# A change to a kernel

A Trainium2 kernel in raw Bass. Each change is traced through the code before it is run; then its result is given, and at the end why.

## The inputs

From the reference program:

~~~python
D_MODEL = 1024
BATCH = 1
SEQ = 512
DEPTH = 1
D_MIX = D_MODEL
D_HGRN = D_MIX // 2
HGRN_HEAD_DIM = 128
HGRN_HEADS = D_HGRN // HGRN_HEAD_DIM
HGRN_CHUNK = 64
D_ATTN = D_MIX - D_HGRN
ATTN_HEAD_DIM = 64
ATTN_HEADS = D_ATTN // ATTN_HEAD_DIM
DILATED_PATTERNS = ((128, 1), (512, 4), (2048, 16))
D_IN_PROJ = 4 * D_HGRN + 3 * D_ATTN
N_EXPERTS = 32
TOP_K = 4
D_EXPERT = D_MODEL
SWIGLU_ALPHA = 1.702
SWIGLU_LIMIT = 7.0
MOE_BLOCK = 128
NORM_EPS = 1e-6
kernel_name = 'hymba_hgrn2_dilated_moe_block'
_drawn_inputs = setup_inputs
def setup_inputs(seed: int = 0) -> dict:
    key = jax.random.key(seed)
    ks = jax.random.split(key, 16)
    f32 = jnp.float32
    nrm = lambda k, shape, scale: jax.random.normal(k, shape, f32) * scale
    return {
        'x': jax.random.normal(ks[0], (BATCH, SEQ, D_MODEL), f32),
        'norm1_g': 1.0 + nrm(ks[1], (DEPTH, D_MODEL), 0.02),
        'w_in': nrm(ks[2], (DEPTH, D_MODEL, D_IN_PROJ), D_MODEL ** -0.5),
        'hgrn_lb_logits': nrm(ks[3], (DEPTH + 1, D_HGRN), 0.5),
        'hgrn_norm_g': 1.0 + nrm(ks[4], (DEPTH, D_HGRN), 0.02),
        'attn_norm_g': 1.0 + nrm(ks[5], (DEPTH, D_ATTN), 0.02),
        'w_out': nrm(ks[6], (DEPTH, D_MIX, D_MODEL), D_MIX ** -0.5),
        'norm2_g': 1.0 + nrm(ks[7], (DEPTH, D_MODEL), 0.02),
        'router_w': nrm(ks[8], (DEPTH, D_MODEL, N_EXPERTS), D_MODEL ** -0.5),
        'router_b': nrm(ks[9], (DEPTH, N_EXPERTS), 0.01),
        'w_up': nrm(ks[10], (DEPTH, N_EXPERTS, D_MODEL, 2 * D_EXPERT), D_MODEL ** -0.5),
        'b_up': nrm(ks[11], (DEPTH, N_EXPERTS, 2 * D_EXPERT), 0.01),
        'w_down': nrm(ks[12], (DEPTH, N_EXPERTS, D_EXPERT, D_MODEL), D_EXPERT ** -0.5),
        'b_down': nrm(ks[13], (DEPTH, N_EXPERTS, D_MODEL), 0.01),
        'final_norm_g': 1.0 + nrm(ks[14], (D_MODEL,), 0.02),
    }
def setup_inputs(seed=0):
    import zlib
    import numpy as np
    out = dict(_drawn_inputs(seed))
    spreads = {}
    factors = {'hgrn_norm_g': 3.163, 'b_up': 8.0, 'b_down': 8.0, 'final_norm_g': 2.872}
    for name, (base, spread) in spreads.items():
        noise = np.random.default_rng([zlib.crc32(name.encode()), seed]).standard_normal(out[name].shape)
        drawn = base * np.exp(spread * noise) if base else spread * noise
        out[name] = __import__('jax').numpy.asarray(drawn.astype(out[name].dtype))
    for name, factor in factors.items():
        out[name] = (out[name] * factor).astype(out[name].dtype)
    return out
~~~

## The kernel

This version passes the check below. Parts that the changes do not touch are left out, as marked.

~~~python
import math
from contextlib import ExitStack
import numpy as np
import concourse.bass as bass
from concourse import mybir
F32 = mybir.dt.float32
F32R = mybir.dt.float32r
I32 = mybir.dt.int32
ALU = mybir.AluOpType
ACT = mybir.ActivationFunctionType
AX = mybir.AxisListType
P = 128
SEQ = 512
TT = SEQ // P
D = 1024
DK = D // P
# ... lines 17 to 22 left out
NE = 32
# ... lines 24 to 30 left out
MAXX = 16
# ... lines 32 to 34 left out
UPC = DK
DNC = DK // 2
NC = UPC + DNC
PH = P // 2
PAIRS = (NE - 4) // 2
SMALLS = (NE - 2) // 2
def shape_constants():
    p = np.arange(P)[:, None]
    f = np.arange(P)[None, :]
    cols = {}
# ... lines 45 to 49 left out
    for delta in range(TT - 1, -1, -1):
        d = P * delta + p - f
        count = np.zeros((P, P))
# ... lines 53 to 69 left out
def hybrid_moe_block(nc, x, norm1_g, w_in, lb_logits, hgrn_g, attn_g, w_out, norm2_g, router_w,
# ... lines 71 to 78 left out
    with ctx:
# ... lines 80 to 92 left out
        def cst(name):
            a, b = where[name]
            return C[:, a:b]
        ident, ones = cst("ident"), cst("ones")
# ... lines 97 to 104 left out
        CNT = at("counts_i", [P, 2 * MAXX + 8], I32)
# ... lines 106 to 122 left out
        AQ = at("aq_T", [P, 4, SEQ])
        AK = at("ak_T", [P, 4, SEQ])
        AV = at("av_rows", [P, TT, HALF])
# ... lines 126 to 184 left out
        BSU = at("bias_sel_up", [64, P], F32R)
        BSD = at("bias_sel_down", [64, P], F32R)
        BSU2 = at("bias_sel_up_half", [64, P], F32R)
        BSD2 = at("bias_sel_down_half", [64, P], F32R)
        ID = at("expert_ids", [P, NE + 1], I32)
        ES = at("bias_row_at", [64, NE + 1])
# ... lines 191 to 208 left out
        PS = ctx.enter_context(nc.psum_tensor("psum", [P, 8, 512], F32))
# ... lines 210 to 280 left out
        Yflat = PS[:, 4:6, :].rearrange("p b f -> p (b f)")
        raw_landed = [S(f"raw_landed{s}") for s in range(RAW)]
        wh_ready, wl_ready, chunk_used = S("wh_ready"), S("wl_ready"), S("chunk_used")
# ... lines 284 to 287 left out
        xh_ready, ah_ready, bsu_ready, bsd_ready = S("xh_ready"), S("ah_ready"), S("bsu_ready"), S("bsd_ready")
# ... lines 289 to 291 left out
        order_ready, ids_ready = S("order_ready"), S("ids_ready")
        class Chunks:
            def __init__(self, reg, mul, off):
                self.reg, self.mul, self.off = reg, mul, off
            def count(self, n, extra=0):
                return self.reg * self.mul + (self.off + n + extra)
# ... lines 298 to 301 left out
            def starts(self, n):
                return self.off + n if self.mul == 0 else NC + n
        CHUNKS = [("up", c) for c in range(UPC)] + [("down", c) for c in range(DNC)]
        FIRST = Chunks(0, 0, 0)
        SECOND = Chunks(0, 0, UPC)
        END = Chunks(0, 0, UPC + NC * (NE - 1))
        THIRD = Chunks(0, 0, UPC + NC)
        LAST = Chunks(0, 0, UPC + NC * (NE - 2))
        def big_chunks(i):
            return Chunks(i, 2 * NC, UPC + 2 * NC)
        def small_chunks(i):
            return Chunks(i, 2 * NC, UPC + 3 * NC)
        def over_chunks(j):
            return Chunks(j, NC, NC * NE)
        SEL0, SEL1, X0, TURNS, X1 = range(5)
        def use_a(e):
            return e * 2 + 5
        def use_x(e):
            return e * 2 + 2
        OVER = use_x(NE) + 2
        block = ctx.enter_context(nc.Block())
        @block.sync
        def _(sp):
            xv = x.rearrange("(t p) d -> p t d", p=P)
            for i in range(TT):
                sp.dma_start(X[:, i, :], xv[:, i, :]).then_inc(S(f"x_in{i}"), 16)
            sp.dma_start(C[:, :], consts).then_inc(S("c_in"), 16)
            sp.dma_start(vec_rows[0:8, :], norm1_g.rearrange("o (k p) -> (o k) p", p=P)).then_inc(S("vec_in"), 16)
            sp.dma_start(vec_rows[8:16, :], lb_logits.rearrange("r (k p) -> (r k) p", p=P)).then_inc(S("vec_in"), 16)
            sp.dma_start(vec_rows[16:20, :], hgrn_g.rearrange("o (k p) -> (o k) p", p=P)).then_inc(S("vec_in"), 16)
            sp.dma_start(vec_rows[20:24, :], attn_g.rearrange("o (k p) -> (o k) p", p=P)).then_inc(S("vec_in"), 16)
            sp.dma_start(rb_row[0:1, :], router_b).then_inc(S("rb_in"), 16)
            for c in range(4 * len(GORDER)):
                if c == 2:
                    sp.wait_ge(S("zero_rows"), 1)
                    sp.dma_start(acc_dram[SEQ:SEQ + P, :], ZR[:, :]).then_inc(S("zeros_out"), 16)
                    sp.dma_start(normed_dram[SEQ:SEQ + P, :], ZR[:, :]).then_inc(S("zeros_out"), 16)
# ... lines 339 to 350 left out
            def load(q, n, m, e):
                kind, c = CHUNKS[n]
                if q.starts(m) >= RAW:
                    sp.wait_ge(chunk_used, q.count(m, 1 - RAW))
                if kind == "up":
                    src = w_up[bass.ds(e, 1), c * P:(c + 1) * P, :].rearrange("e p n -> p (e n)")
                    dst = raw[q.slot(m, RAW)][:, :]
                else:
                    src = w_down[bass.ds(e, 1), 2 * c * P:2 * (c + 1) * P, :].rearrange("e (p t) n -> p (e t n)", t=2)
                    dst = raw[q.slot(m, RAW)][:, :]
                sp.dma_start(dst, src).then_inc(raw_landed[q.slot(m, RAW)], 16)
            def step(q, e_up, e_down, first=0):
                for n in range(first, NC):
                    e = e_up if n < UPC else e_down
                    if e is not None:
                        load(q, n, n if e_up is not None else n - UPC, e)
            freed(sp, "o", HH - 1)
            for n in range(6):
                load(FIRST, n, n, 0)
# ... lines 370 to 375 left out
            load(FIRST, 6, 6, 0)
            load(FIRST, 7, 7, 0)
# ... lines 378 to 389 left out
            def expert_at(n):
                return sp.value_load(ID[0:1, bass.ds(n, 1)], min_val=0, max_val=NE - 1)
            sp.wait_ge(ids_ready, 1)
# ... lines 393 to 398 left out
            e30, e31 = expert_at(NE - 2), expert_at(NE - 1)
# ... lines 400 to 403 left out
            with sp.Fori(0, MAXX) as j:
                with sp.If(nx > j):
                    ex = sp.value_load(CNT[0:1, bass.ds(j + MAXX, 1)], min_val=0, max_val=NE - 1)
# ... lines 407 to 417 left out
        def _(pool):
            pool.memset(warm[:, 0:1], 1.0).then_inc(S("warm"), 1)
            pool.memset(ZR[:, :], 0.0).then_inc(S("zero_rows"), 1)
            def gather(g, col, x_before, rows=P):
# ... lines 422 to 425 left out
                pool.tensor_copy(IDXG[:, 0:1], row_t[:, bass.ds(col, 1)]).then_inc(idxg_ready, 1)
# ... lines 427 to 430 left out
            def scatter(q, col, rows=P):
                pool.tensor_copy(IDXS[:, 0:1], row_t[:, bass.ds(col, 1)]).then_inc(idxs_ready, 1)
# ... lines 433 to 435 left out
                pool.indirect_dma_start(acc_dram, bass.IndirectOffsetOnAxis(IDXS[0:rows, 0:1], 0), Y[0:rows, :], None,
                                        compute_op=ALU.add).then_inc(acc_added, 16)
                pool.wait_ge(acc_added, (q + 1) * 16)
                pool.sem_inc(blocks_added, 1)
            def expert_at(n):
                return pool.value_load(ID[0:1, bass.ds(n, 1)], min_val=0, max_val=NE)
# ... lines 442 to 449 left out
            pool.wait_ge(ids_ready, 1)
# ... lines 451 to 472 left out
        def hgrn_exps(act, h):
# ... lines 474 to 480 left out
            act.activation(KE[:, b, :], DD[:, :], ACT.Exp, scale=-1.0).then_inc(S("exps"), 1)
# ... lines 482 to 485 left out
        def _(act):
# ... lines 487 to 495 left out
            for i in range(TT // 2):
                act.wait_ge(S("r1"), 1)
                act.activation(XN[:, i, :], X[:, i, :], ACT.Copy, scale=r1[:, i:i + 1]).then_inc(S("xn"), 1)
            def w_high(c):
# ... lines 500 to 502 left out
                act.activation(WPH[:, c % 4, :, :], WPR[:, c % 2, :, :], ACT.Copy).then_inc(S("w_in_high"), 1)
# ... lines 504 to 506 left out
            for k in range(DK):
                full(act, "hT", k)
                act.activation(HX[:, k, :], bank("hT", k), ACT.Copy, scale=g1c[:, k:k + 1]).then_inc(S("h_high"), 1)
# ... lines 510 to 517 left out
            for h in range(HH):
                full(act, "q", h)
                act.activation(Q[:, h, :], bank("q", h), ACT.Copy).then_inc(free_sem("q", h), 1)
# ... lines 521 to 525 left out
            for j in range(4):
                full(act, "v", j)
                act.activation(V[:, j, :], bank("v", j), ACT.Copy).then_inc(free_sem("v", j), 1)
            for c in range(12, 16):
                w_high(c)
            def projected(h, j):
# ... lines 532 to 535 left out
                else:
                    buf = {"aq": AQ, "ak": AK, "av": AV}[g]
                    act.activation(buf[:, j, :], bank(g, j), ACT.Copy).then_inc(free_sem(g, j), 1)
# ... lines 539 to 575 left out
            for j in range(4):
                full(act, "oT", j)
                act.activation(HT[:, 4 + j, :], bank("oT", j), ACT.Copy, scale=agc[:, j:j + 1]
                               ).then_inc(free_sem("oT", j), 1)
            for i in range(TT + 1):
# ... lines 581 to 586 left out
                if i:
# ... lines 588 to 590 left out
                    act.activation(H2T[:, (i - 1) % 2, 4:8, :], bank("h2T", i - 1, 1).rearrange("p (k m) -> p k m", m=P),
                                   ACT.Copy).then_inc(free_sem("h2T", i - 1, 1), 1)
# ... lines 593 to 595 left out
            def cast(q, n, m):
                act.wait_ge(raw_landed[q.slot(m, RAW)], (q.turn(m, RAW) + 1) * 16)
                if q.starts(m) >= SPL:
                    act.wait_ge(chunk_used, q.count(m, 1 - SPL))
                act.activation(wh[:, q.slot(m, SPL), :], raw[q.slot(m, RAW)][:, :], ACT.Copy).then_inc(wh_ready, 1)
            def x_high(use, rows=P):
                act.wait_ge(t_full, use + 1)
                act.activation(xh[:, :, 0:rows], T[:, :, 0:rows], ACT.Copy).then_inc(xh_ready, 1)
            def a_high(use, rows=P):
                act.wait_ge(t_full, use + 1)
                act.activation(ah[:, :, 0:rows], T[:, :, 0:rows], ACT.Copy, scale=1.0 / ALPHA).then_inc(ah_ready, 1)
            def up_low_rows(q, up_chunks_end):
                act.wait_ge(chunk_used, up_chunks_end)
                act.wait_ge(a_ready, q)
                act.activation(FU[PH:P, :], U[PH:P, :, :].rearrange("p b f -> p (b f)"), ACT.Copy).then_inc(u_half, 1)
            def down_low_rows(q, down_chunks_end):
                act.wait_ge(chunk_used, down_chunks_end)
                act.wait_ge(blocks_added, q + 1)
                act.activation(FY[PH:P, :], Yflat[PH:P, :], ACT.Copy).then_inc(y_half, 1)
            def silu(q, up_chunks_end):
                act.wait_ge(chunk_used, up_chunks_end)
                if not isinstance(q, int) or q:
                    act.wait_ge(a_ready, q)
                act.activation(LN[:, :], Uflat[:, :, 1], ACT.Copy, bias=1.0).then_inc(lin_ready, 1)
                act.activation(SG[:, :], Uflat[:, :, 0], ACT.Silu, scale=ALPHA).then_inc(u_free, 1)
            def silu_half(fold):
                act.wait_ge(u_folded, fold + 1)
                act.activation(LN[0:PH, :], Uflat[0:PH, :, 1], ACT.Copy, bias=1.0).then_inc(lin_ready, 1)
                act.activation(SG[0:PH, :], Uflat[0:PH, :, 0], ACT.Silu, scale=ALPHA).then_inc(u_free, 1)
            def gated(q, column, rows=P):
                act.wait_ge(y_full, q + 1)
                act.wait_ge(blocks_added, q + 1)
# ... lines 628 to 657 stand in the diff
            x_high(X0)
# ... lines 659 to 687 stand in the diff
                    silu(j + NE, q.count(UPC - 1, 1))
                    a_high(j * 3 + (OVER + 2))
                    for n in range(UPC, NC):
                        cast(q, n, n)
                    gated(j + NE, 0)
            for i in range(TT):
                act.wait_ge(S(f"xf_in{i}"), 16)
                act.activation(YF[:, i, :], XF[:, i, :], ACT.Square, accum_out=ss1[:, i:i + 1]).then_inc(S("ssf"), 1)
# ... lines 696 to 698 left out
        def _(dve):
# ... lines 700 to 704 left out
            def mean_eps(dst, src, n):
                dve.tensor_scalar(dst, src, 1.0 / n, EPS, ALU.mult, ALU.add).then_inc(S("mean_eps"), 1)
            roots = [0]
            def refined(r, mean, tmp):
# ... lines 709 to 713 left out
                return dve.scalar_tensor_tensor(r, tmp, 1.5, r, ALU.add, ALU.mult)
# ... lines 715 to 745 left out
            for h in range(HH):
                freed(dve, "f", h)
                link(dve.tensor_scalar(F[:, h, :], F[:, h, :], oml[:, h:h + 1], lb[:, h:h + 1], ALU.mult, ALU.add))
                dve.tensor_scalar(K[:, h, :], F[:, h, :], -1.0, 1.0, ALU.mult, ALU.add).then_inc(S("f_ready"), 1)
# ... lines 750 to 771 left out
            def scaled(h):
# ... lines 773 to 776 left out
                for buf, by in ((QE, Q), (KE, K), (KD, K), (QB, Q)):
                    dve.tensor_tensor(buf[:, b, :], buf[:, b, :], by[:, h, :], ALU.mult).then_inc(S("qk_scaled"), 1)
# ... lines 779 to 782 left out
            for h in range(HH):
# ... lines 784 to 822 left out
                dve.tensor_scalar(RM[:, :], bank("ss", h), 1.0 / P, EPS, ALU.mult, ALU.add).then_inc(free_sem("ss", h), 1)
# ... lines 824 to 914 left out
            link(dve.tensor_tensor_scan(LG[:, 4, :], cst("tile_go"), LG[:, 3, :], 0.0, ALU.mult, ALU.add))
            link(dve.tensor_reduce(rt[:, 0, :], lgv(2), AX.X, ALU.add))
            link(dve.tensor_scalar(rt[:, 0, :], rt[:, 0, :], -1.0, float(TOPK), ALU.mult, ALU.add))
            link(dve.tensor_tensor(lgv(4), lgv(4), spread(rt[:, 0, :], NE), ALU.is_le))
            link(dve.tensor_tensor(LG[:, 3, :], LG[:, 3, :], LG[:, 4, :], ALU.mult))
            link(dve.tensor_tensor(LG[:, 2, :], LG[:, 2, :], LG[:, 3, :], ALU.add))
# ... lines 921 to 924 left out
            link(dve.tensor_reduce(rt[:, 1, :], lgv(1), AX.X, ALU.add))
# ... lines 926 to 930 left out
            link(dve.scalar_tensor_tensor(LG[:, 5, :], bank("pos")[:, 0:TT * NE], 1.0, LG[:, 2, :], ALU.add, ALU.mult))
            link(dve.tensor_copy(counts, bank("pos")[:, TT * NE:TT * NE + NE]))
            link(dve.tensor_scalar(pos_t[:, :, 0:NE], lgv(5), -1.0, None, ALU.add))
            link(dve.tensor_tensor(vals_t[:, :, 0:NE, 0:1].rearrange("p t e o -> p t (e o)"), spread(cst("tok"), NE), pos_t[:, :, 0:NE], ALU.subtract))
            dve.wait_ge(S("rows_out"), 32 * TT)
            full(dve, "pos")
            dve.tensor_copy(CNT[:, 2:3], bank("pos")[:, 0:1]).then_inc(S("front_done"), 1)
            def order_experts():
                link(dve.scalar_tensor_tensor(key_row, counts, float(NE), cst("iota")[:, 0:NE], ALU.mult, ALU.subtract))
                link(dve.tensor_copy(twice[0:NE, :].rearrange("p (a e) -> p a e", a=2), ident[0:NE, 0:NE].unsqueeze(1).broadcast_to([NE, 2, NE])))
                link(dve.tensor_tensor(diag[0:NE, :], key_row[0:NE, :], ident[0:NE, 0:NE], ALU.mult))
                link(dve.tensor_reduce(key_col, diag[0:NE, :], AX.X, ALU.add))
                link(dve.tensor_scalar(diag[0:NE, 2:NE], key_row[0:NE, 2:NE], key_col, None, ALU.is_gt))
                link(dve.tensor_reduce(rank, diag[0:NE, 2:NE], AX.X, ALU.add))
                link(dve.tensor_scalar(is_small, rank, float(SMALLS), cst("free")[0:NE, 0:1], ALU.is_ge, ALU.mult))
                link(dve.tensor_scalar(place, rank, 2.0, 3.0, ALU.mult, ALU.add))
                link(dve.scalar_tensor_tensor(place, is_small, -float(2 * SMALLS + 1), place, ALU.mult, ALU.add))
                link(dve.tensor_scalar(place, place, cst("free")[0:NE, 0:1], cst("free")[0:NE, 1:2], ALU.mult, ALU.add))
                link(dve.tensor_scalar(perm[0:NE, :], cst("iota")[0:NE, 0:NE + 1], place, None, ALU.is_equal))
                dve.tensor_scalar(diag[0:NE, :], ident[0:NE, 0:NE], is_small, None, ALU.mult).then_inc(order_ready, 1)
                link(dve.tensor_scalar(BSU2[:, PH:P], ones[0:64, 0:PH], 0.0, None, ALU.mult))
                link(dve.tensor_scalar(BSD2[:, PH:P], ones[0:64, 0:PH], 0.0, None, ALU.mult))
                link(dve.tensor_copy(FM[PH:P, 0:PH], ident[PH:P, PH:P]))
                link(dve.tensor_copy(FM[PH:P, PH:P], ident[PH:P, 0:PH]))
# ... lines 955 to 963 stand in the diff
                link(dve.scalar_tensor_tensor(cnt, small_row[:, :], float(PH), counts, ALU.mult, ALU.add))
                link(dve.tensor_scalar(ext, cnt, float(P), None, ALU.is_gt))
                for k in range(2, TT + 1):
                    link(dve.scalar_tensor_tensor(ext, cnt, float(k * P), ext, ALU.is_gt, ALU.add))
                link(dve.tensor_tensor_scan(last, ones[:, 0:NE], ext, 0.0, ALU.mult, ALU.add))
                before, ends = items[:, 0, :, :], items[:, 1, :, :]
                lasts = last.unsqueeze(1).broadcast_to([P, MAXX, NE])
                link(dve.tensor_tensor(before, lasts, spread(cst("item"), NE), ALU.is_le))
                link(dve.tensor_reduce(itf[:, :], before, AX.X, ALU.add))
                link(dve.tensor_tensor(ends, before, lasts, ALU.mult))
                link(dve.tensor_reduce(block_off[:, :], ends, AX.X, ALU.max))
                link(dve.scalar_tensor_tensor(block_off[:, :], block_off[:, :], -1.0, cst("item"), ALU.add, ALU.subtract))
                link(dve.tensor_scalar(block_off[:, :], block_off[:, :], -float(P), None, ALU.mult))
                experts = cst("iota")[:, 0:NE].unsqueeze(1).broadcast_to([P, MAXX, NE])
                link(dve.tensor_tensor(before, experts, spread(itf[:, :], NE), ALU.is_equal))
                link(dve.tensor_tensor(before, before, small_row[:, :].unsqueeze(1).broadcast_to([P, MAXX, NE]), ALU.mult))
                link(dve.tensor_reduce(itf2[:, :], before, AX.X, ALU.add))
                link(dve.scalar_tensor_tensor(block_off[:, :], itf2[:, :], float(PH), block_off[:, :], ALU.mult, ALU.subtract))
                place_of, over_of = itw[:, 1:1 + TT, :], itw[:, 1 + TT:1 + 2 * TT, :]
                smalls = small_row[:, :].unsqueeze(1).broadcast_to([P, TT, NE])
                link(dve.scalar_tensor_tensor(place_of, smalls, float(PH), pos_t[:, :, 0:NE], ALU.mult, ALU.add))
                link(dve.tensor_scalar(over_of, place_of, float(P), None, ALU.is_ge))
                for k in range(2, TT + 1):
                    link(dve.scalar_tensor_tensor(over_of, place_of, float(k * P), over_of, ALU.is_ge, ALU.add))
                link(dve.scalar_tensor_tensor(place_of, over_of, -float(P), place_of, ALU.mult, ALU.add))
                link(dve.tensor_tensor(vals_t[:, :, 0:NE, 0:1].rearrange("p t e o -> p t (e o)"), spread(cst("tok"), NE), place_of, ALU.subtract))
                link(dve.tensor_copy(CNT[:, MAXX:2 * MAXX], itf[:, :]))
                link(dve.tensor_copy(CNT[:, 0:1], last[:, NE - 1:NE]))
                dve.tensor_copy(CNT[:, 1:2], last[:, NE - 1:NE]).then_inc(S("items_ready"), 1)
            def make_sel(col, offset=None):
                for i in range(TT):
                    p_col = pos_t[:, i, bass.ds(col, 1)]
                    if offset is None:
                        ins = dve.tensor_scalar(SEL[:, i, :], cst("iota"), p_col, None, ALU.is_equal)
                    else:
                        ins = dve.tensor_scalar(SEL[:, i, :], cst("iota"), p_col, offset, ALU.subtract, ALU.is_equal)
                    ins.then_inc(sel_ready, 1)
            def slot_rows(use, col):
                dve.wait_ge(t_full, use + 1)
                dve.tensor_tensor(row_t[:, bass.ds(col, 1)], Tflat[:, 0:1], cst("dump_row")[:, 0:1], ALU.add
                                  ).then_inc(slot_ready, 1)
                dve.tensor_copy(gate_t[:, bass.ds(col, 1)], Tflat[:, 1:2]).then_inc(t_free, 1)
            def turn_values():
                sel, pos = LG[:, 2, :], LG[:, 7, :]
                link(dve.tensor_scalar(pos, LG[:, 5, :], -1.0, None, ALU.add))
                link(dve.tensor_tensor_scan(LG[:, 4, :], cst("tile_go"), sel, 0.0, ALU.mult, ALU.add))
                link(dve.tensor_tensor(LG[:, 4, :], LG[:, 4, :], sel, ALU.mult))
                grid = TW.rearrange("p k t e -> p k (t e)")
                turn = cst("iota")[:, 1:1 + TOPK].unsqueeze(2).broadcast_to([P, TOPK, TT * NE])
# ... lines 1013 to 1018 left out
                link(dve.tensor_reduce(turn_pos, TP.rearrange("p k t e -> p (k t) e"), AX.X, ALU.add))
            def turn_sels():
                dve.tensor_tensor(TA.rearrange("p k t m -> p (k t) m"), cst("iota").unsqueeze(1).broadcast_to([P, TOPK * TT, P]),
                                  spread(turn_pos, P), ALU.is_equal).then_inc(S("turn_sels"), 1)
            def turn_rows():
                dve.wait_ge(t_full, TURNS + 1)
                rows = Tflat[:, 0:2 * NE].rearrange("p (e two) -> p e two", two=2)
                dump = cst("dump_row")[:, 0:1]
                dve.tensor_copy(row_t[:, NE:NE + 2], dump.broadcast_to([P, 2]))
                dve.tensor_scalar(row_t[:, 2:NE], rows[:, 2:NE, 0], dump, None, ALU.add).then_inc(turns_ready, 1)
                dve.tensor_copy(gate_t[:, 2:NE], rows[:, 2:NE, 1]).then_inc(t_free, 1)
            def split(q, m):
                dve.wait_ge(wh_ready, q.count(m, 1))
                dve.tensor_tensor(wl[q.slot(m, RAW)][:, :], raw[q.slot(m, RAW)][:, :],
                                  wh[:, q.slot(m, SPL), :].bitcast(F32), ALU.subtract).then_inc(wl_ready, 1)
            def x_low(g):
                dve.wait_ge(xh_ready, g + 1)
                dve.tensor_tensor(xl[:, :, :].rearrange("p k m -> p (k m)"), Tflat,
                                  xh[:, :, :].rearrange("p k m -> p (k m)").bitcast(F32), ALU.subtract).then_inc(t_free, 1)
            def x_low_half(g):
                dve.wait_ge(xh_ready, g + 1)
                dve.tensor_tensor(xh[:, :, PH:P], T[:, :, 0:PH], xh[:, :, 0:PH].bitcast(F32), ALU.subtract).then_inc(t_free, 1)
            def a_low(q):
                dve.wait_ge(ah_ready, q + 1)
                dve.scalar_tensor_tensor(al[:, :, :].rearrange("p k m -> p (k m)"), Tflat, 1.0 / ALPHA,
                                         ah[:, :, :].rearrange("p k m -> p (k m)").bitcast(F32), ALU.mult, ALU.subtract
                                         ).then_inc(t_free, 1)
            def a_low_half(q):
                dve.wait_ge(ah_ready, q + 1)
                dve.scalar_tensor_tensor(ah[:, :, PH:P], T[:, :, 0:PH], 1.0 / ALPHA, ah[:, :, 0:PH].bitcast(F32),
                                         ALU.mult, ALU.subtract).then_inc(t_free, 1)
            def bias_row(buf, row, done, cols=P):
# ... lines 1051 to 1092 stand in the diff
            make_sel(1)
            order_experts()
            split(FIRST, 0)
            ordered()
            slot_rows(SEL1, 1)
            split(FIRST, 1)
            split(FIRST, 2)
            x_low(0)
            split(FIRST, 3)
            turn_values()
            turn_sels()
            for n in range(4, UPC):
# ... lines 1105 to 1125 stand in the diff
                with dve.If(nx > j):
                    ex = dve.value_load(CNT[0:1, bass.ds(j + MAXX, 1)], min_val=0, max_val=NE - 1)
                    q = over_chunks(j)
# ... lines 1129 to 1136 stand in the diff
                    swiglu(j + NE)
                    a_low(j + NE)
                    for n in range(UPC, NC):
                        split(q, n)
            dve.wait_ge(S("gf_in"), 16)
            for i in range(TT):
                dve.wait_ge(S("ssf"), i + 1)
                mean_eps(ss1[:, i:i + 1], ss1[:, i:i + 1], D)
                link(refined(r1[:, i:i + 1], ss1[:, i:i + 1], rtmp[:, 0:1]))
# ... lines 1146 to 1148 left out
        def _(pe):
# ... lines 1150 to 1170 left out
            def project(g, j):
# ... lines 1172 to 1175 left out
                for k in range(DK):
                    if c == 0:
                        freed(pe, "hT", k)
                    for h_part, w_part in ((HL, WPH), (HX, WPH), (HX, WPL)):
                        if rows:
                            ins = pe.matmul(blocks_of(o), h_part[:, k, j * P:(j + 1) * P], w_part[:, :, k, :],
                                            start=(k == 0 and h_part is HL), stop=(k == DK - 1 and w_part is WPL))
                        else:
                            ins = pe.matmul(o, w_part[:, j, k, :], h_part[:, k, :],
                                            start=(k == 0 and h_part is HL), stop=(k == DK - 1 and w_part is WPL))
# ... lines 1186 to 1216 left out
            def hgrn_outputs(h):
# ... lines 1218 to 1233 left out
                pe.matmul(o, ones, SQ[:, :], start=True, stop=True).then_inc(full_sem("ss", h), 1)
# ... lines 1235 to 1344 left out
            def order():
# ... lines 1346 to 1348 left out
                pe.matmul(Yflat[:, 128:128 + NE], ones[0:NE, :], diag[0:NE, :], start=True, stop=True).then_inc(S("order_full"), 1)
# ... lines 1350 to 1357 left out
            def a_transposed(q, use, rows=P):
                pe.wait_ge(a_ready, q + 1)
                pe.wait_ge(t_free, use)
                if rows < P:
                    pe.sem_inc(S("half_turns"), 1)
                for k in range(DK):
                    at_k = k // 2 * 2 * P + k % 2
                    ins = pe.transpose(T[:, k, 0:rows], GL[0:rows, at_k:at_k + 2 * P - 1:2], ident[0:rows, 0:rows])
                ins.then_inc(t_full, 1)
# ... lines 1367 to 1376 left out
            def up(p, sel=None):
                pe.wait_ge(bsu_ready, p + 1)
                pe.wait_ge(t_free, use_x(p) + 1)
                if not isinstance(p, int) or p:
                    pe.wait_ge(u_free, p)
                for j in range(4):
                    pe.matmul(U[:, j, :], (BSU if sel is None else sel)[:, :], bias_hl[:, j * 512:(j + 1) * 512], start=True, stop=False)
            def up_chunk(q, c):
                pe.wait_ge(wl_ready, q.count(c, 1))
                s = q.slot(c, SPL)
                products(U, passes(xh[:, c, :], xl[:, c, :], wh[:, s, :], wl[q.slot(c, RAW)][:, :]), NF, last=(c == UPC - 1)).then_inc(chunk_used, 1)
            def up_chunk_half(q, c):
                pe.wait_ge(wl_ready, q.count(c, 1))
                s = q.slot(c, SPL)
                products(U, half_passes(xh[:, c, :], wh[:, s, :], wl[q.slot(c, RAW)][:, :]), NF, last=(c == UPC - 1)).then_inc(chunk_used, 1)
            def up_fold(fold):
                pe.wait_ge(u_half, fold + 1)
                for j in range(4):
                    ins = pe.matmul(U[:, j, :], FM[PH:P, :], FU[PH:P, j * 512:(j + 1) * 512], start=False, stop=True, skip_group_check=True)
                ins.then_inc(u_folded, 1)
            def down(p, a_use):
                pe.wait_ge(t_free, a_use + 1)
                if not isinstance(p, int) or p:
                    pe.wait_ge(y_ready, p)
            def down_chunk(q, m, c):
                pe.wait_ge(wl_ready, q.count(m, 1))
                s = q.slot(m, SPL)
                for t in range(2):
                    k, w = 2 * c + t, slice(t * D, (t + 1) * D)
                    ins = products(Yp, passes(ah[:, k, :], al[:, k, :], wh[:, s, w], wl[q.slot(m, RAW)][:, w]), D, first=(k == 0))
                ins.then_inc(chunk_used, 1)
            def down_bias(p):
                pe.wait_ge(bsd_ready, p + 1)
                for j in range(2):
                    ins = pe.matmul(Yp[:, j, :], BSD[:, :], bias_hl[:, NF + j * 512:NF + (j + 1) * 512], start=False, stop=True)
                ins.then_inc(y_full, 1)
            def down_bias_half(p):
                pe.wait_ge(bsd_ready, p + 1)
                for j in range(2):
                    pe.matmul(Yp[:, j, :], BSD2[:, :], bias_hl[:, NF + j * 512:NF + (j + 1) * 512], start=True, stop=False)
            def down_chunk_half(q, m, c):
                pe.wait_ge(wl_ready, q.count(m, 1))
                s = q.slot(m, SPL)
                for t in range(2):
                    k, w = 2 * c + t, slice(t * D, (t + 1) * D)
                    ins = products(Yp, half_passes(ah[:, k, :], wh[:, s, w], wl[q.slot(m, RAW)][:, w]), D, last=(k == DK - 1))
                ins.then_inc(chunk_used, 1)
            def down_fold(fold):
                pe.wait_ge(y_half, fold + 1)
                for j in range(2):
                    ins = pe.matmul(Yp[:, j, :], FM[PH:P, :], FY[PH:P, j * 512:(j + 1) * 512], start=False, stop=True, skip_group_check=True)
                ins.then_inc(y_full, 1)
            def big_step(p, q, half_before):
                up(p)
                for c in range(UPC):
                    up_chunk(q, c)
                    if c == 1:
                        a_transposed(p - 1, use_a(p - 1), PH if half_before else P)
                down(p - 1, use_a(p - 1))
                if half_before:
                    down_bias_half(p - 1)
                for c in range(DNC):
                    if half_before:
                        down_chunk_half(q, UPC + c, c)
                    else:
                        down_chunk(q, UPC + c, c)
                    if c == 0:
                        x_transposed(p + 1, use_x(p + 1), PH)
                if not half_before:
                    down_bias(p - 1)
            def small_step(p, q, fold, fold_before):
                up(p, BSU2)
# ... lines 1449 to 1464 stand in the diff
            select(1, SEL1, 1)
            x_transposed(0, X0)
            up(0)
            for c in range(UPC):
                up_chunk(FIRST, c)
                if c == 4:
                    turns()
                if c == 6:
                    x_transposed(1, X1)
            big_step(1, SECOND, False)
            small_step(2, THIRD, 0, None)
            with pe.Fori(0, PAIRS) as i:
                big_step(i * 2 + 3, big_chunks(i), True)
                small_step(i * 2 + 4, small_chunks(i), i + 1, i)
            big_step(NE - 1, LAST, True)
            a_transposed(NE - 1, use_a(NE - 1))
            down_fold(PAIRS)
            down(NE - 1, use_a(NE - 1))
            for c in range(DNC):
                down_chunk(END, c, c)
            down_bias(NE - 1)
            pe.wait_ge(S("items_ready"), 1)
            nx = pe.value_load(CNT[0:1, 0:1], min_val=0, max_val=MAXX)
            with pe.Fori(0, MAXX) as j:
                with pe.If(nx > j):
                    ex = pe.value_load(CNT[0:1, bass.ds(j + MAXX, 1)], min_val=0, max_val=NE - 1)
                    q = over_chunks(j)
                    select(j + 2, j * 3 + OVER, ex)
                    x_transposed(j + NE + 1, j * 3 + (OVER + 1))
                    pe.wait_ge(bsu_ready, j + NE + 1)
                    pe.wait_ge(t_free, j * 3 + (OVER + 2))
                    pe.wait_ge(u_free, j + NE)
                    for n in range(4):
                        pe.matmul(U[:, n, :], BSU[:, :], bias_hl[:, n * 512:(n + 1) * 512], start=True, stop=False)
                    for c in range(UPC):
                        up_chunk(q, c)
                    a_transposed(j + NE, j * 3 + (OVER + 2))
                    down(j + NE, j * 3 + (OVER + 2))
                    for c in range(DNC):
                        down_chunk(q, UPC + c, c)
                    down_bias(j + NE)
def kernel(**inputs):
# ... lines 1507 to 1515 left out
    out = nc.dram_tensor("out", (1, SEQ, D), F32, kind="ExternalOutput").ap()
# ... lines 1517 to 1519 left out
~~~

## The check

Each version is built for the chip and then run in the instruction-level simulator with its race detector on. The run must end, and the outputs must be finite and agree with the reference within bounds. A version can fail by a data race, a semaphore race, a deadlock, NaN or inf, wrong values, a read of memory that it has not written, or a refusal by the build. The simulator fills memory that was never written with NaN and refuses most reads of bytes that still belong to an earlier tile.

## Change 1, to the kernel above

~~~diff
--- before.py
+++ after.py
@@ -628,30 +628,43 @@
                 act.activation(Y[0:rows, :], Yflat[0:rows, :], ACT.Copy, scale=gate_t[0:rows, bass.ds(column, 1)]).then_inc(y_ready, 1)
             def expert_at(n):
                 return act.value_load(ID[0:1, bass.ds(n, 1)], min_val=0, max_val=NE - 1)
-            def big_step(p, q, fold=None, y_col=None, first=0):
-                for n in range(first, NC):
+            def bias_row(buf, row, done, cols=P):
+                act.activation(buf[:, 0:cols], ones[0:64, 0:cols], ACT.Copy, scale=row).then_inc(done, 1)
+            def of_expert(e):
+                return cst("expert_row")[0:64, bass.ds(e, 1)]
+            def of_place(n):
+                return ES[:, bass.ds(n, 1)]
+            def big_step(p, q, fold, y_col):
+                for n in range(NC):
+                    if n == 1:
+                        up_low_rows(p - 1, q.count(UPC - 1 - NC, 1))
+                    if n == 3:
+                        x_high(use_x(p))
+                        silu_half(fold)
+                        bias_row(BSU, of_place(p), bsu_ready)
+                    if n == 6:
+                        gated(p - 2, y_col)
+                    if n == 8:
+                        a_high(use_a(p - 1), PH)
+                        bias_row(BSD2, of_place(p - 1), bsd_ready, PH)
                     cast(q, n, n)
-                    if n == 1 and y_col is not None:
+            def small_step(p, q, y_col, half_rows):
+                for n in range(NC):
+                    if n == 1:
+                        silu(p - 1, q.count(UPC - 1 - NC, 1))
+                    if n == 3:
+                        x_high(use_x(p), PH)
+                        bias_row(BSU2, of_place(p), bsu_ready, PH)
+                    if n == 5 and half_rows:
+                        down_low_rows(p - 2, q.count(0))
+                    if n == 6 and not half_rows:
                         gated(p - 2, y_col)
-                    if n == 3:
-                        a_high(use_a(p - 1), P if fold is None else PH)
-                    if n == 10:
-                        silu(p, q.count(UPC - 1, 1))
-                        x_high(use_x(p + 1), PH)
-            def small_step(p, q, fold, y_col, y_half_rows):
-                for n in range(NC):
+                    if n == 8:
+                        if half_rows:
+                            gated(p - 2, y_col, PH)
+                        a_high(use_a(p - 1))
+                        bias_row(BSD, of_place(p - 1), bsd_ready)
                     cast(q, n, n)
-                    if n == 1 and y_half_rows:
-                        down_low_rows(p - 2, q.count(0))
-                    if n == 3:
-                        a_high(use_a(p - 1))
-                    if n == 4:
-                        gated(p - 2, y_col, PH if y_half_rows else P)
-                    if n == 10:
-                        up_low_rows(p, q.count(UPC - 1, 1))
-                        x_high(use_x(p + 1))
-                    if n == 11:
-                        silu_half(fold)
             act.wait_ge(S("front_done"), 1)
             for n in range(SPL - 1):
                 cast(FIRST, n, n)
@@ -659,29 +672,40 @@
             act.wait_ge(S("turn_sels"), 1)
             for n in range(SPL - 1, UPC):
                 cast(FIRST, n, n)
-            cast(SECOND, 0, 0)
-            cast(SECOND, 1, 1)
-            act.wait_ge(chunk_used, FIRST.count(UPC - 1, 1))
-            x_high(X1)
-            silu(0, FIRST.count(UPC - 1, 1))
-            big_step(1, SECOND, first=2)
             act.wait_ge(ids_ready, 1)
-            small_step(2, THIRD, 0, 0, False)
+            for n in range(NC):
+                if n == 5:
+                    act.wait_ge(chunk_used, FIRST.count(UPC - 1, 1))
+                    x_high(X1)
+                    bias_row(BSU, of_place(1), bsu_ready)
+                    silu(0, FIRST.count(UPC - 1, 1))
+                if n == 8:
+                    a_high(use_a(0))
+                    bias_row(BSD, of_place(0), bsd_ready)
+                cast(SECOND, n, n)
+            small_step(2, THIRD, 0, False)
             with act.Fori(0, PAIRS) as i:
-                big_step(i * 2 + 3, big_chunks(i), fold=i, y_col=expert_at(i * 2 + 1))
-                small_step(i * 2 + 4, small_chunks(i), i + 1, expert_at(i * 2 + 2), True)
-            big_step(NE - 1, LAST, fold=PAIRS, y_col=expert_at(NE - 3))
+                big_step(i * 2 + 3, big_chunks(i), i, expert_at(i * 2 + 1))
+                small_step(i * 2 + 4, small_chunks(i), expert_at(i * 2 + 2), True)
+            big_step(NE - 1, LAST, PAIRS, expert_at(NE - 3))
+            e30, e31 = expert_at(NE - 2), expert_at(NE - 1)
+            cast(END, UPC, 0)
+            silu(NE - 1, END.count(UPC - 1 - NC, 1))
+            for n in range(UPC + 1, NC):
+                cast(END, n, n - UPC)
             down_low_rows(NE - 2, END.count(0))
-            gated(NE - 2, expert_at(NE - 2), PH)
             a_high(use_a(NE - 1))
-            for n in range(UPC, NC):
-                cast(END, n, n - UPC)
-            gated(NE - 1, expert_at(NE - 1))
+            bias_row(BSD, of_place(NE - 1), bsd_ready)
+            gated(NE - 2, e30, PH)
+            gated(NE - 1, e31)
             act.wait_ge(S("items_ready"), 1)
             nx = act.value_load(CNT[0:1, 0:1], min_val=0, max_val=MAXX)
             with act.Fori(0, MAXX) as j:
                 with act.If(nx > j):
                     q = over_chunks(j)
+                    ex = act.value_load(CNT[0:1, bass.ds(j + MAXX, 1)], min_val=0, max_val=NE - 1)
+                    bias_row(BSU, of_expert(ex), bsu_ready)
+                    bias_row(BSD, of_expert(ex), bsd_ready)
                     x_high(j * 3 + (OVER + 1))
                     for n in range(UPC):
                         cast(q, n, n)
@@ -955,9 +979,9 @@
             def ordered():
                 dve.wait_ge(S("order_full"), 1)
                 link(dve.memset(ID[:, NE:NE + 1], NE))
-                dve.tensor_scalar(ID[:, 0:NE], Yflat[:, 0:NE], float(SEQ), None, ALU.add).then_inc(ids_ready, 1)
                 link(dve.tensor_copy(ES[:, :], Yflat[0:64, 64:64 + NE + 1]))
                 link(dve.tensor_copy(small_row[:, :], Yflat[:, 128:128 + NE]))
+                dve.tensor_scalar(ID[:, 0:NE], Yflat[:, 0:NE], float(SEQ), None, ALU.add).then_inc(ids_ready, 1)
             def overflow_items():
                 cnt = itw[:, 0, :]
                 ext, last = small[:, 96:128], small[:, 128:160]
@@ -1051,42 +1075,29 @@
                 dve.tensor_scalar(buf[:, 0:cols], ones[0:64, 0:cols], row, None, ALU.mult).then_inc(done, 1)
             def of_expert(e):
                 return cst("expert_row")[0:64, bass.ds(e, 1)]
-            def of_place(n):
-                return ES[:, bass.ds(n, 1)]
             def swiglu(q, rows=P):
                 dve.wait_ge(lin_ready, q + 1)
                 dve.tensor_scalar(LN[0:rows, :], LN[0:rows, :], LIMIT + 1.0, 1.0 - LIMIT, ALU.min, ALU.max).then_inc(lin_clipped, 1)
                 dve.wait_ge(u_free, q + 1)
                 dve.wait_ge(lin_clipped, q + 1)
                 dve.scalar_tensor_tensor(GL[0:rows, :], SG[0:rows, :], SILU_LIMIT, LN[0:rows, :], ALU.min, ALU.mult).then_inc(a_ready, 1)
-            def big_step(p, q, half_before, first=0):
-                for n in range(first, NC):
+            def big_step(p, q):
+                for n in range(NC):
+                    if n == 3:
+                        x_low(p)
+                        swiglu(p - 1, PH)
+                    if n == 8:
+                        a_low_half(p - 1)
                     split(q, n)
-                    if n == 3:
-                        if half_before:
-                            a_low_half(p - 1)
-                            bias_row(BSD2, of_place(p - 1), bsd_ready, PH)
-                        else:
-                            a_low(p - 1)
-                            bias_row(BSD, of_place(p - 1), bsd_ready)
-                    if n == 9:
-                        bias_row(BSU2, of_place(p + 1), bsu_ready, PH)
-                    if n == 10:
-                        x_low_half(p + 1)
-                    if n == 11:
-                        swiglu(p)
             def small_step(p, q):
                 for n in range(NC):
+                    if n == 1:
+                        swiglu(p - 1)
+                    if n == 3:
+                        x_low_half(p)
+                    if n == 8:
+                        a_low(p - 1)
                     split(q, n)
-                    if n == 3:
-                        a_low(p - 1)
-                        bias_row(BSD, of_place(p - 1), bsd_ready)
-                    if n == 9:
-                        bias_row(BSU, of_place(p + 1), bsu_ready)
-                    if n == 10:
-                        x_low(p + 1)
-                    if n == 11:
-                        swiglu(p, PH)
             make_sel(0)
             bias_row(BSU, of_expert(0), bsu_ready)
             slot_rows(SEL0, 0)
@@ -1105,21 +1116,23 @@
                 split(FIRST, n)
                 if n == 6:
                     turn_rows()
-            split(SECOND, 0)
-            split(SECOND, 1)
-            bias_row(BSU, of_place(1), bsu_ready)
-            x_low(1)
-            swiglu(0)
-            big_step(1, SECOND, False, first=2)
+            for n in range(NC):
+                if n == 5:
+                    x_low(1)
+                    swiglu(0)
+                if n == 8:
+                    a_low(0)
+                split(SECOND, n)
             small_step(2, THIRD)
             with dve.Fori(0, PAIRS) as i:
-                big_step(i * 2 + 3, big_chunks(i), True)
+                big_step(i * 2 + 3, big_chunks(i))
                 small_step(i * 2 + 4, small_chunks(i))
-            big_step(NE - 1, LAST, True)
+            big_step(NE - 1, LAST)
+            split(END, 0)
+            swiglu(NE - 1)
+            for n in range(1, DNC):
+                split(END, n)
             a_low(NE - 1)
-            bias_row(BSD, of_place(NE - 1), bsd_ready)
-            for n in range(UPC, NC):
-                split(END, n - UPC)
             overflow_items()
             nx = dve.value_load(CNT[0:1, 0:1], min_val=0, max_val=MAXX)
             with dve.Fori(0, MAXX) as j:
@@ -1129,8 +1142,6 @@
                     dve.wait_ge(blocks_added, j + NE + 1)
                     make_sel(ex, block_off[:, bass.ds(j, 1)])
                     slot_rows(j * 3 + OVER, 0)
-                    bias_row(BSU, of_expert(ex), bsu_ready)
-                    bias_row(BSD, of_expert(ex), bsd_ready)
                     x_low(j + NE + 1)
                     for n in range(UPC):
                         split(q, n)
@@ -1449,16 +1460,15 @@
                 for c in range(UPC):
                     up_chunk_half(q, c)
                     if c == 1:
+                        if fold_before is not None:
+                            down_fold(fold_before)
                         a_transposed(p - 1, use_a(p - 1))
-                    if c == 2 and fold_before is not None:
-                        down_fold(fold_before)
                 down(p - 1, use_a(p - 1))
                 for c in range(DNC):
                     down_chunk(q, UPC + c, c)
                     if c == 0:
+                        up_fold(fold)
                         x_transposed(p + 1, use_x(p + 1))
-                    if c == 1:
-                        up_fold(fold)
                 down_bias(p - 1)
             select(0, SEL0, 0)
             order()
~~~

### Trace

1. Hunks in order.
 - ACT helpers: adds an ACT `bias_row`, `of_expert` and `of_place` (BSU, BSD, BSU2, BSD2, ES; `bsu_ready`, `bsd_ready`). `big_step` and `small_step` now do silu, x_high and the U low-row copy at the head of the step after.
 - ACT driver: the SECOND step is unrolled, END is reordered, and the overflow items write the bias selectors on ACT.
 - DVE `ordered`: the `ids_ready` increment moves after the ES and small_row copies.
 - DVE steps: `swiglu`, `x_low` and `x_low_half` move to the next step; bias rows are gone except the one for expert 0.
 - DVE driver: SECOND and END are unrolled; the overflow bias rows are removed.
 - PE `small_step`: `down_fold` comes before `a_transposed`, and `up_fold` moves from c == 1 to c == 0 (U, Yp; `u_half`, `y_half`).

2. Does ACT read ES before it is written? ES is copied before the `ID` write that increments `ids_ready`, and ACT runs `act.wait_ge(ids_ready, 1)` before the first `of_place`. The `link` body is left out. The zeroed columns of BSU2 and BSD2 come from `order_experts`, issued earlier on DVE with links, so PE's wait on `bsu_ready` or `bsd_ready` reaches them through ACT. The new operand is an ACT Copy with a per-partition scale in SBUF, a form the Trainium skill's ScalarE page permits.

3. Are the bias counts right? `bsu_ready`: DVE gives 1 for expert 0. ACT gives p = 1 in SECOND, p = 2 in THIRD, 3 to 30 in the loop, and 31 in LAST: total 32. Overflow item 0 waits for `j + NE + 1` = 33, which its own row supplies. `bsd_ready`: places 0 to 31 give 32. ACT's first write of BSU follows `chunk_used` >= 8, so `up(0)` has read the old one. In the overflow, `gated(NE-1)` has waited for `y_full` 32, after the last reads of both selectors. The counts agree.

4. How deep is the cast ring? The value of SPL is left out. In the passing code ACT casts SPL - 1 chunks and then waits for `turn_sels`, while DVE runs `split(FIRST, 3)` before `turn_sels()`. Cast 3 must therefore precede that wait, so SPL is at least 5.

5. Can the earlier `up_fold` block? PE stops after chunk 8 of a small step, with 9 chunks of it used. ACT must cast chunks 9 to 11 and then chunk 0 of the next step (relative 12) before `up_low_rows` at n == 1. Cast 12 waits for 13 - SPL <= 8 used chunks. It proceeds, `u_half` comes, and PE goes on to `x_transposed`.

6. Can the earlier `down_fold` block? It follows chunk 1 of a small step. ACT does `down_low_rows` before cast 5, and cast 4 waits for 5 - SPL <= 0 chunks of this step. The copy itself waits only for the previous step's chunks and for the scatter before it, so this holds too.

7. First trips of the T handshake. Uses are SEL0 = 0, SEL1 = 1, X0 = 2, TURNS = 3, X1 = 4, then `use_a(e)` = 2e + 5 and `use_x(e)` = 2e + 2. DVE's `t_free` increments are two `slot_rows`, `x_low(0)` and `turn_rows`, making 4. In SECOND, `x_low(1)` makes 5 and `a_low(0)` makes 6. PE's `a_transposed(0, 5)` needs 5, and `x_transposed(2, 6)` needs 6 if it waits as `a_transposed` does (its body is left out). These match.

8. Middle trip, p = 3. On entry `t_free` is 4 + 2*2 = 8. `x_low(3)` at n == 3 makes 9; PE's `up(3)` waits for `use_x(3) + 1` = 9 and `a_transposed(2, 9)` for 9. `a_low_half(2)` makes 10, and `down(2, 9)` waits for 10. PE then transposes x for p = 4 as use 10, and its release now comes from the small step that follows. Every step therefore owes one x release to its successor.

9. Who pays that debt after the last step? In step 31 PE still executes, inside `big_step(NE - 1, LAST, True)`, `x_transposed(p + 1, use_x(p + 1), PH)`: x of place 32 into T as use 66. The old ACT step did `x_high(use_x(p + 1), PH)` and the old DVE step `x_low_half(p + 1)` for p = 31. The new `big_step(NE - 1, ...)` consumes only place 31. After it, DVE runs `split(END, 0)`, `swiglu(NE - 1)`, splits 1 to 3 and `a_low(NE - 1)`. ACT runs cast, `silu`, casts, `down_low_rows` and `a_high`. Neither has an x action for use 66.

10. Count it. After step 31, `t_free` = 4 + 31 x-releases (places 1 to 31) + 31 a-releases (0 to 30) = 66. PE next runs `a_transposed(NE - 1, use_a(NE - 1))` with use = 67 and `pe.wait_ge(t_free, use)`. It needs 67. The old code had x places 1 to 32, giving exactly 67.

11. Could anything else raise `t_free`? The next DVE increment is `a_low(31)`. It waits for `ah_ready` >= 32, whose increment is ACT's `a_high(use_a(31))`, which waits for `t_full` >= 68. That value is produced by the very `a_transposed` that PE is blocked on. Pool and SP show no increment of `t_free` in the printed lines. The later overflow `x_low(33)` would also be one short, since it waits for `xh_ready` 34, which agrees with the missing pair.

12. Does PE get that far? In step 31 it needs x of 31, a of 30, `y_ready` 30 from `gated(29)` at n == 6, and `bsd_ready` 31 at n == 8; all are supplied. The END silu threshold is `END.count(UPC - 1 - NC, 1)` = 8 + 372 + 8 - 12 = 376, equal to `LAST.count(UPC - 1, 1)` = 8 + 360 + 8. DVE can thus finish `swiglu(31)` and supply `a_ready` 32, leaving `t_free` as PE's missing condition.

13. Remaining places. U is read on ACT only while PE waits for `u_half` or `u_free`. xh is overwritten only after `t_full` shows that the previous up chunks are complete, or in SECOND after the explicit `chunk_used` wait. No race shows before the stall.

14. Weighing: the moved bias rows and folds hold by count. The missing consumer of use 66 stops PE at the last `a_transposed`, with `t_free` at 66 against 67, while DVE and ACT wait for PE. This depends on no timing, so a deadlock is the forecast.

Verdict before the run: it deadlocks (chance of passing: 4 in 100).

### Result

The version deadlocked.

~~~text
DeadlockException: Deadlock detected!
simulate(): machine quiescent with 39 timeline(s) still parked — deadlock:
  core 0 I-1151: parked on SemWait { wait: SyncWait { sync_type: semaphore, id: 149, ant_name: Some("y_ready"), wait_mode: sem_ge_imm, wait_value: Some(31), wait_reg: None }, receive_overhead_ns: 8 }
  core 0 I-2073: parked on SemWait { wait: SyncWait { sync_type: semaphore, id: 131, ant_name: Some("t_full"), wait_mode: sem_ge_imm, wait_value: Some(68), wait_reg: None }, receive_overhead_ns: 8 }
  core 0 I-3402: parked on SemWait { wait: SyncWait { sync_type: semaphore, id: 142, ant_name: Some("ah_ready"), wait_mode: sem_ge_imm, wait_value: Some(32), wait_reg: None }, receive_overhead_ns: 7 }
[cut]
~~~

## Trying a fix

Steps 8 to 11 found this fault. Use 66 lacks its x release. `t_full` 68 is ACT's `a_high(use_a(NE - 1))`, `ah_ready` 32 is DVE's `a_low(NE - 1)`, and `y_ready` 31 is likely Pool's scatter of place 30. PE's `t_free` 67 is in the cut part.

~~~diff
--- before.py
+++ after.py
@@ -692,4 +692,5 @@
             cast(END, UPC, 0)
             silu(NE - 1, END.count(UPC - 1 - NC, 1))
+            x_high(use_x(NE), PH)
             for n in range(UPC + 1, NC):
                 cast(END, n, n - UPC)
@@ -1131,4 +1132,5 @@
             split(END, 0)
             swiglu(NE - 1)
+            x_low_half(NE)
             for n in range(1, DNC):
                 split(END, n)
~~~

The pair releases use 66, so `t_free` reaches 67 for PE; `xh_ready` reaches 33, so overflow item 0 supplies 34. Of the T handshake, PE's x transpose needs only `t_free` 66, already given by `a_low_half(30)`, and `t_full` 67 proves that the last reads of `xh` ended. Later counts match: `a_low(31)` makes 68, which is OVER. The remaining risk is a race or wait in left-out bodies that the stall hid, such as the bias rows or overflow on ACT. Chance of passing: 86 in 100.

The patched version passed the check.

The pass confirms that the added pair closes the stall. The printed part of the message does not show PE's wait for `t_free` 67; that it stands in the cut part is inferred from steps 9 to 11. It is a cure; it was not run on a chip. It gives up no part of the change, but still converts place 32, which no up chunk reads. PE's `if c == 0:` is another place to mend, with renumbering. "PE's x transpose needs only `t_free` 66" guesses at the left-out body of `x_transposed`. The pass does not show whether an overflow item ran.

## Why change 1 failed

The deciding rule is the code's own semaphore arithmetic: each use of T owes one `t_free`, and the next use waits for the total. Before the change, the tail of each ACT and DVE step released the x that PE transposed in that same step, so the last big step paid for place 32 itself. A chip would hang too, since unsatisfiable semaphore waits are a kernel hang by the Trainium skill's page on debugging hangs (not run).

The trace in hindsight. The forecast was right. Steps 9 and 10 decided it, and step 11's two thresholds are in the message.

Step 13 is false where it says "U is read on ACT only while PE waits for `u_half` or `u_free`". `up_low_rows` needs only the last up chunk used, so PE may be in `down_chunk` 0, and `silu` and `silu_half` may read U during down chunks. PE is then writing Yp or T, not U.

Step 7 left the wait of `x_transposed` open, its body being left out, and step 2 rested on the unseen `link`. The patched version settles that the moved bias rows and earlier folds pass this check together, though no run tested them alone. Step 11's mismatch at the overflow `x_low(33)` is gone there, since the added `x_high` supplies the missing `xh_ready`.

To carry over. When consumers of a shared buffer move from the end of one pipeline step to the start of the next, check that the producer in the final step still has a consumer, and total the release semaphore against the next wait after the loop.
